# A change to a kernel

A Trainium2 kernel in raw Bass. Each change is traced through the code before it is run; then its result is given, and at the end why.

## The inputs

From the reference program:

~~~python
D_MODEL = 1024
BATCH = 1
SEQ = 512
DEPTH = 2
NSA_HEADS = 8
NSA_KV_HEADS = 2
NSA_GROUP = NSA_HEADS // NSA_KV_HEADS
HEAD_DIM = 64
ROPE_DIMS = HEAD_DIM // 4
ROPE_THETA = 500000.0
CMP_BLOCK = 32
CMP_STRIDE = 16
CMP_HIDDEN = 2 * HEAD_DIM
SLC_BLOCK = 64
SLC_TOPK = 16
WINDOW = 512
Q_BLOCK = 128
SLC_Q_CHUNK = 32
NSA_WIDTH = NSA_HEADS * HEAD_DIM
KV_WIDTH = NSA_KV_HEADS * HEAD_DIM
S5_WIDTH = 256
S5_GROUP_CH = 16
S5_GROUPS = S5_WIDTH // S5_GROUP_CH
S5_STATE = 64
N_BRANCHES = 2
N_EXPERT_GROUPS = 4
EXPERTS_PER_GROUP = 8
N_EXPERTS = N_EXPERT_GROUPS * EXPERTS_PER_GROUP
EXPERT_TOP_K = 2
EXPERT_FF = 512
MOE_BLOCK = 128
RMS_EPS = 1e-6
NEG_BIG = -1e30
IN_COLS = NSA_WIDTH + 6 * KV_WIDTH + 3 * NSA_HEADS + S5_WIDTH + N_BRANCHES * D_MODEL
kernel_name = 'hybrid_nsa_s5_hiermoe_trunk'
~~~

The reference program's inputs, by name, type and shape:

~~~text
x: float32 [1, 512, 1024]
positions: int32 [1, 512]
norm_mix: float32 [2, 1024]
norm_ffn: float32 [2, 1024]
w_in: float32 [2, 1024, 3608]
q_gain: float32 [2, 64]
k_gain: float32 [2, 64]
cmp_k_pos: float32 [2, 32, 64]
cmp_k_w1: float32 [2, 2048, 128]
cmp_k_w2: float32 [2, 128, 64]
cmp_v_pos: float32 [2, 32, 64]
cmp_v_w1: float32 [2, 2048, 128]
cmp_v_w2: float32 [2, 128, 64]
s5_a_re: float32 [2, 16, 64]
s5_a_im: float32 [2, 16, 64]
s5_log_dt: float32 [2, 16]
s5_b_re: float32 [2, 16, 64, 16]
s5_b_im: float32 [2, 16, 64, 16]
s5_c_re: float32 [2, 16, 16, 64]
s5_c_im: float32 [2, 16, 16, 64]
s5_d: float32 [2, 256]
s5_glu: float32 [2, 256, 512]
proj_nsa: float32 [2, 512, 1024]
proj_s5: float32 [2, 256, 1024]
w_out: float32 [2, 1024, 1024]
router_group: float32 [2, 1024, 4]
router_group_bias: float32 [2, 4]
router_expert: float32 [2, 1024, 32]
router_expert_bias: float32 [2, 32]
expert_gate: float32 [2, 32, 1024, 512]
expert_up: float32 [2, 32, 1024, 512]
expert_down: float32 [2, 32, 512, 1024]
~~~

## The kernel

This version passes the check below. Parts that the changes do not touch are left out, as marked.

~~~python
from contextlib import ExitStack
import itertools
import numpy as np
import concourse.bass as bass
from concourse import mybir
F32 = mybir.dt.float32
I32 = mybir.dt.int32
BF16 = mybir.dt.bfloat16
ALU = mybir.AluOpType
ACT = mybir.ActivationFunctionType
AX = mybir.AxisListType
P = 128
D = 1024
S = 512
NT = S // P
KD = D // P
# ... lines 17 to 21 left out
HALF = 8
# ... lines 23 to 29 left out
CH = 2 * SCH
NE = 32
# ... lines 32 to 39 left out
SCALE = DH ** -0.5
C_Q, C_KC, C_KS, C_G, C_U, C_GA, C_GS = 0, 512, 768, 1280, 1304, 1560, 2584
CW = 256
# ... lines 43 to 48 left out
GATES = [0, 1, 2, 3, 8, 9, 10, 11, 12, 13, 14, 15, 4, 5, 6, 7]
CHUNKS = ([("w_in", C_Q, KD, CW), ("w_in", C_Q + CW, KD, CW), ("w_in", C_KS, KD, CW), ("w_in", C_U, KD, CW),
           ("w_in", C_KC, KD, CW)]
          + [("w_in", C_GA + CW * (g // 2), KD, CW) for g in GATES[::2]]
# ... lines 53 to 60 stand in the diff
GROUPS += [x for t in range(NT) for x in (("tq", t), ("tk", t))]
GROUPS += [("hid", 0), ("hid", 1), ("cmp", 0), ("cmp", 1), ("tkc", 0)]
GIDX = {g: i for i, g in enumerate(GROUPS)}
# ... lines 64 to 88 stand in the diff
def head_cols(i):
    return slice((NCMP + 1) * i, (NCMP + 1) * (i + 1))
def first_tr(n):
    return sum(key_tiles(u) for u in UNITS[:n])
def copied(n, kt):
    return sum((key_tiles(u) + 1 - kt % 2) // 2 for u in UNITS[:n]) + kt // 2 + 1
def trunk(nc, a, out):
    with ExitStack() as ctx:
# ... lines 97 to 99 left out
        def sem(name, part="mix"):
            s = ctx.enter_context(nc.semaphore(name))
            if part:
                sems[part].append(s)
            return s
        x = sb("x", [P, NT, D])
        h = sb("h", [P, NT, D])
        hT = sb("hT", [P, KD, S])
        raw = h
# ... lines 109 to 113 left out
        def view(at_kb, *shape):
            n = int(np.prod(shape))
            v = arena[:, int(at_kb * KB):int(at_kb * KB) + n]
            names = "abcd"[:len(shape)]
            if len(shape) == 1:
                return v
            return v.rearrange(f"p ({' '.join(names)}) -> p {' '.join(names)}", **dict(zip(names, shape)))
# ... lines 121 to 125 left out
        KINDS = ("gate", "up", "down")
# ... lines 127 to 132 left out
        def by_halves(i, last):
            return i < 2 or (last and i >= LOADS - 4)
# ... lines 135 to 143 left out
        share = spare_slot[:, 0:NT * P].rearrange("p (t c) -> p t c", t=NT)
        share_b = spare_slot[:, NT * P:2 * NT * P].rearrange("p (t c) -> p t c", t=NT)
# ... lines 146 to 151 stand in the diff
        w_last = view(64, KD, CW + 24)
        k2 = view(76, 2, KVH + 1, S // 2)
        w1 = view(82, 2, 16, P)
        prob = view(76, 2, GRP, S)
        pT = view(92, 4, S)
        oT = view(100, GRP, S)
# ... lines 158 to 170 left out
        sT = view(110, 2, S)
        rot_c, rot_s = (view(114 + 4 * i, NST, S5J) for i in range(2))
        zval, zsig = (view(114 + 4 * i, 2, S) for i in range(2))
        gT = view(122, 2, S)
        sq = view(122, D)
        spare = spare_slot
        w_glu = spare[:, D:2 * D].rearrange("p (k n) -> p k n", k=2)
        bbt = spare[:, 2 * D:2 * D + 512].rearrange("p (i t c) -> p i t c", i=4, t=NST)
        sbm = spare[:, 2 * D + 512:2 * D + 768].rearrange("p (i t c) -> p i t c", i=2, t=NST)
        toep = spare[:, 0:D].rearrange("p (t i c) -> p t i c", t=NST, i=S5L)
# ... lines 181 to 186 stand in the diff
        rt = view(104.25, 8, NE)
        lg = view(105.25, NT, NR)
# ... lines 189 to 194 left out
        before = h[:, 2, 0:P]
# ... lines 196 to 214 left out
        cost = sb("cost", [P, 5, HALF])
# ... lines 216 to 252 left out
        bank = ctx.enter_context(nc.psum_tensor("bank", [P, 8, 512], F32))
# ... lines 254 to 267 left out
        ring_in = [sem(f"ring_in{i}") for i in range(NRING)]
# ... lines 269 to 274 left out
        for n in ("sums", "mean", "root", "h", "tr", "hT"):
# ... lines 276 to 291 left out
        y_done = sem("y_done")
        gelu_done = sem("gelu_done")
# ... lines 294 to 299 stand in the diff
        qk_ready = sem("qk_ready")
        kcn_ready = sem("kcn_ready")
# ... lines 302 to 366 left out
        def last_use(c):
            if c < 3:
# ... lines 369 to 377 stand in the diff
            def __call__(self, ins):
# ... lines 379 to 383 left out
            def do(self, ins):
                self(ins)
                self.sync()
# ... lines 387 to 402 left out
        def _(pool):
            n = [0]
            def step(ins):
# ... lines 406 to 438 left out
            with pool.Fori(0, DEPTH) as l:
# ... lines 440 to 448 left out
                def gather(idx):
                    pool.indirect_dma_start(xrow, None, x_rows[:, :], bass.IndirectOffsetOnAxis(ap=idx, axis=0),
                                            bounds_check=S - 1, oob_is_err=False).then_inc(rows_in, 16)
                def scatter(idx):
                    pool.indirect_dma_start(y_rows[:, :], bass.IndirectOffsetOnAxis(ap=idx, axis=0), yslot, None,
                                            bounds_check=2 * S - 1, oob_is_err=False).then_inc(y_out, 16)
# ... lines 455 to 490 left out
        def _(sp):
            sp.dma_start(x[:, 0, :], a["x"][0][0:P, :]).then_inc(x_tile[0], 16)
            with sp.Fori(0, DEPTH) as l:
                def small(s, dst, src):
                    sp.dma_start(dst, src, allow_slow_non_contiguous=True).then_inc(s, 16)
                def weights(c):
                    name, col, k, n = CHUNKS[c]
                    if chunk_before(c) is not None:
                        sp.wait_ge(*last_use(chunk_before(c)))
                    dst = ring[RING_AT[c]].rearrange("p (k n) -> p k n", k=k)
                    if name == "proj_nsa":
                        src = lay(name, l)[:, col:col + n].rearrange("(j g d) n -> j d g n", j=KVH, g=GRP)
                        for j in range(KVH):
                            for g in range(GRP):
                                sp.dma_start(dst[DH * j:DH * j + DH, g, :], src[j, :, g, :]).then_inc(ring_in[RING_AT[c]], 16)
                    else:
                        src = lay(name, l)[:, col:col + n].rearrange("(k p) n -> p k n", p=P)
                        sp.dma_start(dst, src).then_inc(ring_in[RING_AT[c]], 16)
# ... lines 509 to 513 left out
                wait_reg(sp, pe_left, l + 1)
# ... lines 515 to 545 left out
                for k in range(2):
                    sp.dma_start(rows[:, k, :], a["x"][0]).then_inc(y_blank, 16)
                for c in range(5, len(CHUNKS)):
                    weights(c)
                def load(i, pair, last=False):
                    w = a["expert_" + KINDS[i % 6 // 2]]
                    if by_halves(i % LOADS, last):
                        n = KD * FF // 2
                        src = w[bass.ds(l * NE + 2 * pair, 2), :, :].rearrange("o (p k) n -> p o (k n)", p=P)
                        d = sp.dma_start(half_of(i).rearrange("p e k n -> p e (k n)"), src[:, :, n * (i % 2):n * (i % 2) + n])
                    else:
                        src = w[bass.ds(l * NE + 2 * pair + i % 2, 1), :, :]
                        d = sp.dma_start(slot_of(i), src.rearrange("o (p k) n -> p (o k) n", p=P))
                    d.then_inc(slot_in[i % LOADS % NSLOT], 16)
                def freed(i):
                    return {"gate": gate_free, "up": up_free}[KINDS[i % 6 // 2]]
                sp.wait_ge(o_evac, 8)
                for c in range(2):
                    cols = slice(512 * c, 512 * c + 512)
# ... lines 565 to 570 stand in the diff
                for i in range(2, 7):
                    load(i, i // 6)
                sp.wait_ge(out_mm, 2 * NT - 1)
                load(7, 1)
                sp.wait_ge(out_mm, 2 * NT)
                leave(sp, left_mix)
                sp.wait_ge(x_out, 32 * NT)
                load(8, 1)
                sp.wait_ge(rows_in, 16)
                load(9, 1)
                sp.wait_ge(rounds_ready, 1)
                nb = sp.value_load(rounds[0:1, 0:1], min_val=1, max_val=MAXR)
                earlier = sp.value_load(rounds[0:1, 1:2], min_val=0, max_val=PAIRS * (MAXR - 1))
                def refill(j, base, pair, last=False):
                    i = j % LOADS
                    prev = last_load(i) if j >= LOADS else j - NSLOT
                    if KINDS[prev % 6 // 2] == "down":
                        wait_reg(sp, down_free, base + (prev // 6 + 1))
                    else:
                        done = prev % 2 + 1 if by_halves(prev, last) else 2
                        wait_reg(sp, freed(prev), base * 2 + (prev // 6 * 2 + done))
# ... lines 592 to 597 left out
                wait_reg(sp, up_free, earlier * 2 + 2 * (PAIRS - 1))
                wait_reg(sp, y_out, earlier * 16 + 16 * (PAIRS - 1))
# ... lines 600 to 602 left out
                wait_reg(sp, gate_free, earlier * 2 + 2 * PAIRS)
                leave(sp, left_exp)
            for t in range(NT):
                sp.wait_ge(x_tile[t], 16 * (DEPTH + 1))
                sp.dma_start(out[0][P * t:P * t + P, :], x[:, t, :]).then_inc(out_sem, 16)
            sp.wait_ge(out_sem, 16 * NT)
        N_S5_IN = 16 * (2 + 2 + 2 + 2 + 1)
        def ring_count(c):
            return sum(16 * HEADS if CHUNKS[i][0] == "proj_nsa" else 16 for i in range(c + 1) if RING_AT[i] == RING_AT[c])
        @block.tensor
        def _(pe):
            def chunk(c):
                pe.wait_ge(ring_in[RING_AT[c]], ring_count(c))
                return ring[RING_AT[c]].rearrange("p (k n) -> p k n", k=CHUNKS[c][2])
            def turn(t):
                pe.wait_ge(norm["mix", "h"], t + 1)
                for q in range(2):
                    i = 2 * t + q
                    if i >= 4:
                        pe.wait_ge(norm["mix", "hT"], i - 3)
# ... lines 623 to 626 left out
            def mm(dst, pairs, tap=None):
                for i, (w, m) in enumerate(pairs):
                    r = pe.matmul(dst, w, m, start=(i == 0), stop=(i == len(pairs) - 1))
                    if tap is not None and i >= len(pairs) - 4:
# ... lines 631 to 658 stand in the diff
                    pe.wait_ge(pj_evac, i - NBANK + 1)
                b = bank[:, i % NBANK, :]
                kind = g[0]
                if kind == "tok" and g[1] == 2:
                    pe.wait_ge(norm["mix", "hT"], 2 * g[2] + 2)
                if kind == "u":
                    w = chunk(3)
                    r = mm(b, [(w[:, k, P * g[1]:P * g[1] + P], hT[:, k, :]) for k in range(KD)])
                elif kind in ("kc", "vc"):
                    w = chunk(4)
                    o = P * (kind == "vc")
                    r = mm(b, [(w[:, k, o:o + P], hT[:, k, :]) for k in range(KD)], tap)
                elif kind == "tok" and g[1] == 5:
                    pe.wait_ge(last_in, 16)
                    r = mm(b[:, 0:CW + 24], [(hT[:, k, P * g[2]:P * g[2] + P], w_last[:, k, :]) for k in range(KD)])
                elif kind == "tok":
                    w = chunk(g[1] - 2)
                    r = mm(b[:, 0:CW], [(hT[:, k, P * g[2]:P * g[2] + P], w[:, k, :]) for k in range(KD)], tap)
                elif kind == "hid":
# ... lines 678 to 681 left out
                    for m in range(CSTR):
                        for c in range(2):
                            r = pe.matmul(bank[:, (i + c) % NBANK, 0:n * NCMP].rearrange("p (h c) -> p h c", h=n),
                                          w1[:, c, m, :], k2[:, c, :, m:m + CSTR // 2 * (NCMP - 1) + 1:CSTR // 2],
                                          start=(m == 0), stop=(m == CSTR - 1))
# ... lines 687 to 693 stand in the diff
                    pe.wait_ge(pj_evac, GIDX[("hid", g[1])] + 1)
                    if g[1] == 0:
# ... lines 696 to 703 left out
                elif kind == "tq":
# ... lines 705 to 708 left out
                elif kind == "tk":
# ... lines 710 to 717 left out
            def s5_step(g):
                kind = g[0]
# ... lines 720 to 735 left out
                elif kind == "s5k":
# ... lines 737 to 745 left out
                elif kind == "s5v":
# ... lines 747 to 749 left out
                    for i in range(2):
                        for t in range(NST):
                            r = pe.matmul(bank[:, S5B + 2 * i + t // 4, P * (t % 4):P * (t % 4) + P], s5in[:, i, t, :],
# ... lines 753 to 759 stand in the diff
                        cols = slice(S5J * i, S5J * i + S5J)
                        for part in range(3):
                            for j in range(4):
                                t = 4 * k + j
                                w = toep[:, t, i, :] if part == 0 else s5out[:, part - 1, t, i, :]
                                m = us5[:, t, :] if part == 0 else s5x[:, part - 1, t, :]
                                r = pe.matmul(bank[CH * j:CH * j + CH, S5B + k, cols], w, m,
# ... lines 767 to 774 stand in the diff
                if br == CMPB:
                    if n:
# ... lines 777 to 780 left out
                    pe.matmul(bank[:, 0, 0:P].rearrange("p (i c) -> p i c", i=4), ident_h[:, :],
                              cmpmask_h[:, qt, :].unsqueeze(1).broadcast_to([P, 4, NCMP + 1]), start=False, stop=True)                        .then_inc(score_done, 4)
                    return
                keys = kT[:, br - 1, 0:nk]
                for i in range(4):
                    g, j = 2 * gp + i // 2, i % 2
                    pe.wait_ge(exp_done, 4 * n if UNITS[n - 1][2] == CMPB and i == 0 else 4 * (n - 1) + i + 1)
                    rows = slice(DH * j, DH * j + DH)
# ... lines 789 to 792 left out
            def values(n):
# ... lines 794 to 806 left out
                def add_tile(kt):
# ... lines 808 to 812 left out
                    else:
                        for j in range(KVH):
                            v = raw[:, kt, 640 + 256 * (br - 1) + DH * j:640 + 256 * (br - 1) + DH * j + DH]
# ... lines 816 to 819 left out
                if br == CMPB and u >= 1:
                    pe.wait_ge(o_evac, u)
# ... lines 822 to 828 stand in the diff
                    if kt == 2 and nt == 4:
                        turn_tile(3)
                    add_tile(kt)
            def merge():
                ws = chunk(13)
                for m in range(KD):
                    wa = chunk(14 + m // 4)
# ... lines 836 to 873 left out
            def prefix(t):
                pe.wait_ge(member_ready, t + 1)
                dst = bank[:, 6 + t % 2, 64:64 + NE]
# ... lines 877 to 926 left out
            def experts(l):
# ... lines 928 to 936 left out
                def both(dst, moving, first, cols, n, half=None, second_half=None):
# ... lines 938 to 945 left out
                def pair(pp, base, last):
# ... lines 947 to 951 left out
                    def matrix(dst, first, free, second_half=None):
                        if by_halves(first, last):
                            for half in range(2):
                                landed(first + half)
                                both(dst, xg, first, slice(0, FF), KD, half, second_half).then_inc(free, 1)
                        else:
                            landed(first, first + 1)
                            both(dst, xg, first, slice(0, FF), KD, None, second_half).then_inc(free, 2)
# ... lines 960 to 978 left out
                    for rows in range(2) if last else (None,):
                        landed(*((6 * pp + 4, 6 * pp + 5) if rows is None else (6 * pp + 4 + rows,)))
                        for half in range(2):
                            if rows != 1:
                                wait_reg(pe, y_ready, it * 2 + (1 + half))
# ... lines 984 to 998 left out
                for t, half in NEAR:
                    by_products = l == DEPTH - 1 and t == NT - 1
                    if t == 0:
                        wait_reg(pe, y_ready, earlier * 2 + (2 * PAIRS + 1 + half))
# ... lines 1003 to 1021 left out
            for l in range(DEPTH):
# ... lines 1023 to 1036 left out
                pe.wait_ge(norm["mix", "hT"], 2 * NT)
# ... lines 1038 to 1047 left out
                    group(("tok", c, 3))
                s5_step(("s5v", 0))
# ... lines 1050 to 1056 stand in the diff
                group(("cmp", 1))
# ... lines 1058 to 1075 stand in the diff
                leave(pe, left_mix)
                enter(pe, exp_clear, l)
# ... lines 1078 to 1081 left out
        def _(act):
# ... lines 1083 to 1110 left out
            def evac(g):
# ... lines 1112 to 1114 left out
                kind = g[0]
# ... lines 1116 to 1126 left out
                elif kind == "tok":
                    if g[1] == 5:
                        act.activation(gsig[:, g[2], :], b[:, CW:CW + 24], ACT.Copy).then_inc(ng_copied, 1)
                    r = act.activation(raw[:, g[2], CW * (g[1] - 2):CW * (g[1] - 1)], b[:, 0:CW], ACT.Copy)
                elif kind == "hid":
                    act.activation(hb[:, g[1]:g[1] + 1], b[:, KVH * NCMP:KVH * NCMP + 1], ACT.Copy).then_inc(act_chain, 1)
# ... lines 1133 to 1135 left out
                elif kind == "cmp":
                    if g[1] == 0:
                        r = act.activation(kcraw[0:NCMP, :], b[0:NCMP, 0:P], ACT.Copy)
                    else:
                        act.wait_ge(kv_zero, 2)
                        for i in range(4):
                            o = DH * (i % 2)
                            r = act.activation(vcs[head_cols(i), i // 2, o:o + DH][0:NCMP], b[head_cols(i), 0:DH][0:NCMP], ACT.Copy)
                elif kind == "tq":
                    r = act.activation(qT[:, :, P * g[1]:P * g[1] + P], b.rearrange("p (g t) -> p g t", g=GRP), ACT.Copy,
                                       scale=-SCALE)
                elif kind == "tk":
                    r = act.activation(kT[:, :, P * g[1]:P * g[1] + P],
                                       b[:, 0:2 * P].rearrange("p (g t) -> p g t", g=2), ACT.Copy)
                elif kind == "tkc":
                    for hh in range(KVH):
                        rows = slice(DH * hh, DH * hh + DH)
                        r = act.activation(kcT[rows, hh, 0:NCMP], b[rows, 0:NCMP], ACT.Copy)
                r.then_inc(pj_evac, 1)
            def qk_roots(t):
# ... lines 1156 to 1164 stand in the diff
                    r = act.activation(zval[:, m, :], bank[:, FB, :], ACT.Copy, scale=0.5)
# ... lines 1166 to 1171 stand in the diff
            def gelus(k):
                act.wait_ge(y_done, k + 1)
                act.activation(gT[:, k, :].rearrange("p (c i) -> p i c", i=S5L),
                               bank[:, S5B + k, :].rearrange("p (i c) -> p i c", i=S5L), ACT.Gelu_apprx_tanh)\
                   .then_inc(gelu_done, 1)
            def exp(n, i):
                qt, gp, br = UNITS[n]
# ... lines 1179 to 1185 left out
                act.activation(p, s, ACT.Exp, scale=-1.0,
                               bias=nbias[:, n % 2, i:i + 1], accum_out=rsum[:, n % 2, i:i + 1])\
                   .then_inc(exp_done, 1)
            def evac_prob(n, kt):
                w = P if UNITS[n][2] == CMPB else 4 * P
# ... lines 1191 to 1194 left out
                act.activation(pT[:, c % 4, 0:w], bank[:, 4, 0:w], ACT.Copy).then_inc(evac_act, 1)
# ... lines 1196 to 1210 left out
            for l in range(DEPTH):
# ... lines 1212 to 1223 left out
                if l == 0:
                    act.wait_ge(rope_angle, 2)
                    act.activation(sint[:, :, :], ang, ACT.Sin).then_inc(rope_done, 1)
                    act.activation(cost[:, :, :], angc, ACT.Sin).then_inc(rope_done, 1)
# ... lines 1228 to 1237 left out
                evac(("u", 1))
                qk_roots(1)
# ... lines 1240 to 1278 stand in the diff
                        if i == 1 and key_tiles(UNITS[n]) > 2:
# ... lines 1280 to 1287 stand in the diff
                act.wait_ge(r_exp_in, 1)
                act.activation(rs[:, 8:12, :].rearrange("p g t -> p t g"), lg[:, :, 0:4], ACT.Exp).then_inc(r_exp, 1)
# ... lines 1290 to 1296 left out
                with act.Fori(0, nb * PAIRS) as it:
                    wait_reg(act, gate_free, it * 2 + 2)
                    act.activation(hid, bank[:, 2, :], ACT.Silu, scale=slot_root).then_inc(silu_done, 1)
                    wait_reg(act, at_done, it + 1)
                    act.activation(actT.rearrange("p a b -> p (a b)"), bank[:, 6, :], ACT.Copy).then_inc(at_ready, 1)
                    wait_reg(act, half_done, it + 1)
                    wait_reg(act, yslot_free, it + 1)
                    act.activation(yslot[:, 0:512], bank[:, 4, :], ACT.Copy).then_inc(y_ready, 1)
                    wait_reg(act, down_free, it + 1)
                    act.activation(yslot[:, 512:1024], bank[:, 5, :], ACT.Copy).then_inc(y_ready, 1)
                leave(act, left_exp)
        @block.vector
        def _(dve):
# ... lines 1310 to 1316 left out
            def reduce_angle(link, src, k, sin_in, cos_in, last):
# ... lines 1318 to 1325 left out
                TS(cos_in, cos_in, PI_MAX, -PI_MAX, ALU.min, ALU.max).then_inc(last, 1)
                TS(sin_in, sin_in, PI_MAX, -PI_MAX, ALU.min, ALU.max).then_inc(last, 1)
# ... lines 1328 to 1358 left out
            def copy_turned(t):
                if t == 0:
                    dve.wait_ge(gain_in, 16)
                for i in range(2 * t, 2 * t + 2):
                    q = i % 2
                    dve.wait_ge(norm["mix", "tr"], i + 1)
                    TT(hT[:, 4 * q:4 * q + 4, P * t:P * t + P], bank[:, 4 + i % 4, :].rearrange("p (k t) -> p k t", k=4),
                       bc(g_mix[:, 4 * q:4 * q + 4], P), ALU.mult).then_inc(norm["mix", "hT"], 1)
            for l in range(DEPTH):
# ... lines 1368 to 1454 left out
                def turned(x, rows, col, slot):
                    n = int(np.prod(x.shape[1:-1]))
                    x1, x2 = x[..., 0:HALF], x[..., HALF:2 * HALF]
# ... lines 1458 to 1524 left out
                def place_taps():
                    dve.wait_ge(taps_done, 1)
                    for i in range(S5L):
                        for b in range(i, S5L):
                            d = b - i
                            dst = toep[CH * (S5L - 1 - i):CH * (S5L - i), :, b, :]
# ... lines 1531 to 1553 left out
                def chunk_scan():
# ... lines 1555 to 1563 left out
                    do(TT(w[2], w[2], w[3], ALU.subtract))
                    for t in range(NST):
                        dec = decay[:, t:t + 1].broadcast_to([P, S5J])
# ... lines 1567 to 1575 left out
                    TT(s5x[:, 0, :, 1:S5J], s5w[0][:, :, 0:n], s5w[2][:, :, 0:n], ALU.subtract).then_inc(states_ready, 1)
                    dve.wait_ge(states_ready, 1)
# ... lines 1578 to 1585 stand in the diff
                do(TT(K3, K3, mid(k_gain[0:NCMP, :], 2), ALU.mult))
                rope([(K3, 0)], slice(0, NCMP), NT)
# ... lines 1588 to 1595 stand in the diff
                    qt, gp, br = UNITS[n]
                    nk = P * (qt + 1)
# ... lines 1598 to 1607 left out
                def weigh(n):
                    qt, gp, br = UNITS[n]
# ... lines 1610 to 1628 left out
                        dve.wait_ge(pv_done, c - 3)
                    dve.tensor_copy(pT[:, c % 4, :], bank[:, 5, :]).then_inc(evac_dve, 1)
# ... lines 1631 to 1646 stand in the diff
                    TT(mergedT[:, m, :], gates[:, m, :], gates[:, 8 + m, :], ALU.add).then_inc(merged, 1)
                V = lambda i: rs[:, i, :]
# ... lines 1649 to 1653 left out
                def rstd(t):
# ... lines 1655 to 1658 left out
                    dve.reciprocal(row_root[:, t, :], stat[:, 2, t:t + 1].broadcast_to([P, NROOT])).then_inc(norm["ffn", "rstd"], 1)
# ... lines 1660 to 1786 left out
                late = Chain(dve, exp_chain)
# ... lines 1788 to 1806 left out
                def add_near(t):
                    if l + 1 < DEPTH or t < NT - 1:
                        dve.wait_ge(comb_step, 2 * t + 2)
                    dve.wait_ge(y_near, NEAR.index((t, 1)) + 1)
# ... lines 1811 to 1864 left out
~~~

## The check

Each version is built for the chip and then run in the instruction-level simulator with its race detector on. The run must end, and the outputs must be finite and agree with the reference within bounds. A version can fail by a data race, a semaphore race, a deadlock, NaN or inf, wrong values, a read of memory that it has not written, or a refusal by the build. The simulator fills memory that was never written with NaN and refuses most reads of bytes that still belong to an earlier tile.

## Change 1, to the kernel above

~~~diff
--- before.py
+++ after.py
@@ -53,8 +53,13 @@
           + [("proj_s5", 0, 2, D), ("proj_nsa", 0, 4, 512), ("proj_nsa", 512, 4, 512)])
 NRING = 4
 KEEP = (4, 3, 6)
-RING_AT = [0, 1, 2] + [3, 3] + [(c + 2) % NRING for c in range(5, len(CHUNKS))]
+PLAIN = 2
+FAST = 8 - PLAIN
+C_FAST = 5 + PLAIN
+RING_AT = [0, 1, 2] + [3, 3] + [3, 2] + [0, 2] * (FAST // 2) + [1, 0, 2]
 def chunk_before(c):
+    if c == C_FAST + FAST:
+        return c - 2
     return max((i for i in range(c) if RING_AT[i] == RING_AT[c]), default=None)
 TOKS = [[("tok", c, t) for c in range(2, 6)] for t in range(NT)]
 GROUPS = TOKS[0] + TOKS[1] + [("u", 0), ("u", 1)] + TOKS[2] + [("kc", 0), ("vc", 0)] + TOKS[3]
@@ -64,25 +69,36 @@
 NBANK = 3
 S5B = 3
 FB = 7
-FILL = [("gate", i) for i in GATES[:8]] + [("z", m) for m in range(4)] + [("gate", i) for i in GATES[8:]]
+STAGES = ((1, 6), (2, 7), (4, 5), (3,))
+FILL = [("gate", i) for i in GATES[:2 * PLAIN]]
+FAST_STAGES = [("fast", j, s) for j in range(FAST) for s in range(4)]
+FILL += FAST_STAGES[:18] + [("z", 0)] + FAST_STAGES[18:20] + [("z", m) for m in range(1, 4)] + FAST_STAGES[20:]
 FIDX = {g: i for i, g in enumerate(FILL)}
-FLEN = [KD if g[0] == "gate" else 2 for g in FILL]
-FILL_AHEAD = 52
-FILLED = FILL_AHEAD // KD
+def fill_cost(g):
+    return 2 * KD if g[0] == "gate" else 4 if g[0] == "z" else KD // 2 * len(STAGES[g[2]])
+FILLED = 2 * PLAIN + 5
+FILL_AHEAD = sum(fill_cost(g) for g in FILL[:FILLED])
 CMPB, SLC, WIN = range(3)
 UNITS = [(qt, gp, br) for qt in range(NT) for gp in range(GRP // 2) for br in range(3)]
-FILL_AT = [5, 4, 3, 2]
+FILL_LAST = 2
+FILL_AT = [8, 6, 2, 6, 6, 6,
+           2, 6, 6, 6, 2, 6,
+           6, 2, 6, 2, 2, 2,
+           2, 6, 2, 2, 2, 2]
 NEAR = [(t, half) for t in range(4) for half in range(2)]
 NEAR_BANK = [4, 0, 6, 2]
 def fill_steps():
-    at = itertools.accumulate(x for u in UNITS for x in (FILL_AT[u[0]] - 1, 1))
-    at = list(at)
-    ends = [sum(FLEN[:i + 1]) - FILL_AHEAD for i in range(len(FILL))]
+    at = list(itertools.accumulate(x for n in FILL_AT for x in (n, FILL_LAST)))
+    ends = [e - FILL_AHEAD for e in itertools.accumulate(fill_cost(g) for g in FILL)]
     return [next((n for n, d in enumerate(at) if d >= e), len(at)) for e in ends]
 FILL_STEP = fill_steps()
 GATE_S5_AT = FILL_STEP[FIDX[("z", 3)]] // 2 + 1
+BY_ACT = {g: i + 1 for i, g in enumerate(g for g in FILL if g[0] != "fast")}
+BY_DVE = {g: i + 1 for i, g in enumerate(FAST_STAGES)}
 def fills_ending(step):
-    return [i for i in range(FILLED, len(FILL)) if FILL_STEP[i] == step]
+    return [g for i, g in enumerate(FILL) if i >= FILLED and FILL_STEP[i] == step]
+def tanh_at(step):
+    return [j for j in range(FAST) if FILL_STEP[FIDX[("fast", j, 3)]] + 2 == step]
 def key_tiles(unit):
     qt, gp, br = unit
     return 1 if br == CMPB else qt + 1
@@ -146,6 +162,8 @@
         diag = spare_slot[:, 3 * NT * P:3 * NT * P + 2 * P].rearrange("p (k c) -> p k c", k=2)
         shareT = spare_slot[:, 2 * NT * P:3 * NT * P].rearrange("p (t c) -> p t c", t=NT)
         ring = [view(8 * i, KD * CW) for i in range(NRING)]
+        fast_w = [view(16 * i, KD, CW) for i in range(2)]
+        fast_s = [[view(16 * i + 8 + 2 * k, KD // 2, P) for k in range(3)] for i in range(2)]
         gates = view(32, 16, S)
         qT = view(64, GRP, S)
         kT = view(72, 2, S)
@@ -181,6 +199,7 @@
         cT = spare[:, 2 * D + 768:2 * D + 1280].rearrange("p (i k n) -> p i k n", i=2, k=2)
         dmat = spare[:, 2 * D + 1280:2 * D + 1536].rearrange("p (t c) -> p t c", t=NST)
         rtmp = spare[:, 2 * D:2 * D + 384].rearrange("p (i g d) -> p i g d", i=4, g=12)
+        fast_u = spare[:, 2432:2432 + S]
         gsig = spare[:, 3840:3840 + 24 * NT].rearrange("p (t n) -> p t n", t=NT)
         w_o = view(64, 2, KD, 512)
         xT = view(96, 2, KD, P)
@@ -294,6 +313,10 @@
         sT_ready = sem("sT_ready")
         fill_done = sem("fill_done")
         fill_evac = sem("fill_evac")
+        half_sum = sem("half_sum")
+        w_sums = sem("w_sums")
+        h_sums = sem("h_sums")
+        gate_ready = sem("gate_ready")
         gsig_ready = sem("gsig_ready")
         qk_mean = sem("qk_mean")
         qk_root = sem("qk_root")
@@ -369,9 +392,29 @@
                 return pj_done, GIDX[("tok", c + 2, NT - 1)] + 1
             if c < 5:
                 return pj_done, GIDX[[("u", 1), ("vc", 0)][c - 3]] + 1
-            if c < 13:
+            if c < C_FAST:
                 return fill_done, FIDX[("gate", GATES[2 * (c - 5) + 1])] + 1
+            if c < C_FAST + FAST:
+                return fill_done, FIDX[("fast", c - C_FAST, 3)] + 1
             return merge_mm, KD // 2 if c == 14 else KD
+        LOW, HIGH = slice(0, KD // 2), slice(KD // 2, KD)
+        EARLY, LATE = slice(0, S // 2), slice(S // 2, S)
+        def fast_weights(j):
+            w, (s1, s2, s4) = fast_w[j % 2], fast_s[j % 2]
+            one, two = slice(0, P), slice(P, 2 * P)
+            return dict(a11=w[:, LOW, one], a12=w[:, HIGH, one], a21=w[:, LOW, two], a22=w[:, HIGH, two],
+                        s1=s1, s2=s2, s3=w[:, LOW, two], s4=s4)
+        def fast_tokens():
+            t4 = raw[:, :, 512:1024].rearrange("p t (b x d) -> p t b x d", b=2, x=2)[:, :, :, 0, :]
+            return dict(b11=hT[:, LOW, EARLY], b12=hT[:, LOW, LATE], b21=hT[:, HIGH, EARLY], b22=hT[:, HIGH, LATE],
+                        t1=raw[:, :, 0:256], t2=raw[:, :, 256:512], t3=hT[:, LOW, LATE], t4=t4)
+        FACTORS = {1: ("a11", "b11"), 6: ("s2", "t2"), 2: ("a12", "b21"), 7: ("s3", "t3"), 5: ("s1", "t1"),
+                   4: ("a22", "t4"), 3: ("s4", "b22")}
+        def fast_gates(j):
+            return GATES[2 * (PLAIN + j)]
+        def fast_bank(n):
+            half = slice(0, S // 2) if n in (1, 2, 4) else slice(S // 2, S)
+            return bank[:, FB, half]
         class Chain:
             def __init__(self, eng, s):
                 self.eng, self.s, self.n = eng, s, 0
@@ -565,6 +608,7 @@
                     sp.dma_start(w_o[:, c], lay("w_out", l)[:, cols].rearrange("(k p) n -> p k n", p=P))\
                       .then_inc(w_o_in[c], 16)
                 sp.wait_ge(sT_ready, 2)
+                sp.wait_ge(half_sum, len(BY_DVE))
                 for i in range(2):
                     load(i, 0)
                 sp.wait_ge(merged, KD)
@@ -631,28 +675,52 @@
                         s5_step(("s5k", tap + i - (len(pairs) - 4)))
                 return r
             filled = [0, 0]
-            def fill(n, one_group=False):
-                for left in range(n, 0, -1):
+            def filled_before(i):
+                g = FILL[i - 1]
+                if i and g[0] == "fast":
+                    pe.wait_ge(half_sum, BY_DVE[g])
+                elif i:
+                    pe.wait_ge(fill_evac, BY_ACT[g])
+            def fast_product(j, n, k):
+                if n == 1 and k == 0:
+                    chunk(C_FAST + j)
+                elif n == 6 and k == 0:
+                    pe.wait_ge(h_sums, 2)
+                    pe.wait_ge(w_sums, 4 * j + 2)
+                elif n == 7 and k == 0:
+                    pe.wait_ge(h_sums, 4)
+                    pe.wait_ge(w_sums, 4 * j + 3)
+                elif n == 3 and k == 0:
+                    pe.wait_ge(w_sums, 4 * j + 4)
+                a, b = FACTORS[n]
+                dst, w, h = fast_bank(n), fast_weights(j)[a][:, k, :], fast_tokens()[b][:, k]
+                if n == 4:
+                    dst = dst.rearrange("p (b d) -> p b d", b=2)
+                return pe.matmul(dst, w, h, start=(n in (1, 7, 4) and k == 0), stop=(k == KD // 2 - 1))
+            def fill(cost):
+                while cost > 0 and filled[0] < len(FILL):
                     i, k = filled
-                    if i == len(FILL):
-                        return 0
-                    if one_group and k == 0 and left < n:
-                        return left
-                    kind, m = FILL[i]
-                    if k == 0 and i:
-                        pe.wait_ge(fill_evac, i)
-                    if kind == "gate":
-                        w = chunk(5 + GATES.index(m) // 2)
-                        lhs, rhs = w[:, k, P * (m % 2):P * (m % 2) + P], hT[:, k, :]
+                    kind, m = FILL[i][:2]
+                    if k == 0:
+                        filled_before(i)
+                    if kind == "fast":
+                        stage = STAGES[FILL[i][2]]
+                        r = fast_product(m, stage[k // (KD // 2)], k % (KD // 2))
+                        each = 1
                     else:
-                        pe.wait_ge(gelu_done, 2)
-                        lhs, rhs = w_glu[:, k, P * m:P * m + P], gT[:, k, :]
-                    last = k == FLEN[i] - 1
-                    r = pe.matmul(bank[:, FB, :], lhs, rhs, start=(k == 0), stop=last)
+                        if kind == "gate":
+                            w = chunk(5 + GATES.index(m) // 2)
+                            lhs, rhs, n = w[:, k, P * (m % 2):P * (m % 2) + P], hT[:, k, :], KD
+                        else:
+                            pe.wait_ge(gelu_done, 2)
+                            lhs, rhs, n = w_glu[:, k, P * m:P * m + P], gT[:, k, :], 2
+                        r = pe.matmul(bank[:, FB, :], lhs, rhs, start=(k == 0), stop=(k == n - 1))
+                        each = 2
+                    last = (k + 1) * each == fill_cost(FILL[i])
                     if last:
                         r.then_inc(fill_done, 1)
                     filled[:] = [i + 1, 0] if last else [i, k + 1]
-                return 0
+                    cost -= each
             def group(g, tap=None):
                 i = GIDX[g]
                 if i >= NBANK:
@@ -687,7 +755,7 @@
                             if m == CSTR - 1 and c == 0:
                                 r.then_inc(pj_done, 1)
                         if m % 4 < 3:
-                            fill(1)
+                            fill(2)
                     r.then_inc(pj_done, 1)
                     return
                 elif kind == "cmp":
@@ -753,7 +821,7 @@
                                           us5[:, t, :], start=True, stop=True)
                             if i == 1 and t == NST - 1:
                                 r.then_inc(chunk_done, 1)
-                            fill(1)
+                            fill(2)
                 else:
                     pe.wait_ge(states_ready, 2)
                     for k, i in [(s // S5L, s % S5L) for s in range(g[1], g[2])]:
@@ -767,8 +835,8 @@
                                               start=(part == 0), stop=(part == 2))
                             if i == S5L - 1 and part == 2:
                                 r.then_inc(y_done, 1)
-                            if part < 2 or i % 2 == 0:
-                                fill(1)
+                            if part < 2 or i == 0:
+                                fill(2)
             def scores(n):
                 qt, gp, br = UNITS[n]
                 nk = NCMP if br == CMPB else P * (qt + 1)
@@ -822,7 +890,7 @@
                 if n == 0:
                     pe.wait_ge(gelu_done, 2)
                 turn_tile(0)
-                fill(1)
+                fill(FILL_LAST)
                 for kt in range(1, min(nt, 3)):
                     turn_tile(kt)
                 for kt in range(nt):
@@ -1050,7 +1118,7 @@
                 for t in range(NT):
                     group(("tq", t))
                     group(("tk", t))
-                    fill(1)
+                    fill(2)
                 group(("hid", 0))
                 s5_step(("s5y", 0, 1))
                 group(("cmp", 0))
@@ -1058,18 +1126,16 @@
                 s5_step(("s5y", 1, S5L))
                 group(("tkc", 0))
                 s5_step(("s5y", S5L, 2 * S5L))
-                assert filled == [FILLED, FILL_AHEAD % KD]
+                assert filled == [FILLED, 0]
                 pe.wait_ge(pj_evac, len(GROUPS))
                 pe.wait_ge(gelu_done, 1)
                 scores(0)
                 for n in range(len(UNITS)):
-                    rest = fill(FILL_AT[UNITS[n][0]] - 1, one_group=True)
+                    fill(FILL_AT[n])
                     if n + 1 < len(UNITS):
                         scores(n + 1)
-                    fill(rest)
                     values(n)
-                fill(FLEN[0] * len(FILL))
-                pe.wait_ge(fill_evac, len(FILL))
+                fill(2 * KD * len(FILL))
                 pe.wait_ge(sT_ready, 2)
                 merge()
                 project_out_and_route()
@@ -1156,9 +1222,9 @@
                 cols = slice(16 * t, 16 * t + 16) if t < NT else slice(64, 66)
                 act.wait_ge(qk_mean, t + 1)
                 act.activation(qstat[:, 2, cols], qstat[:, 1, cols], ACT.Sqrt).then_inc(qk_root, 1)
-            def evac_fill(i):
-                act.wait_ge(fill_done, i + 1)
-                kind, m = FILL[i]
+            def evac_fill(g):
+                kind, m = g[:2]
+                act.wait_ge(fill_done, FIDX[g] + 1)
                 if kind == "gate":
                     r = act.activation(gates[:, m, :], bank[:, FB, :], ACT.Tanh, scale=0.5)
                 elif m < 2:
@@ -1166,6 +1232,17 @@
                 else:
                     r = act.activation(zsig[:, m - 2, :], bank[:, FB, :], ACT.Tanh, scale=0.5)
                 r.then_inc(fill_evac, 1)
+            def tanh_fast(j):
+                act.wait_ge(half_sum, BY_DVE[("fast", j, 3)])
+                for k in range(2):
+                    g = gates[:, fast_gates(j) + k, :]
+                    act.activation(g, g, ACT.Tanh, scale=0.5).then_inc(gate_ready, 1)
+            def evac_fills(step):
+                for g in fills_ending(step):
+                    if g in BY_ACT:
+                        evac_fill(g)
+                for j in tanh_at(step):
+                    tanh_fast(j)
             def table_of(function, n):
                 act.activation(hb[:, 0:1], some[:, :], function).then_inc(act_chain, 1)
                 act.wait_ge(act_chain, n)
@@ -1240,39 +1317,33 @@
                 for g in TOKS[2] + [("kc", 0), ("vc", 0)] + TOKS[3]:
                     evac(g)
                 qk_roots(2)
-                evac_fill(0)
+                evac_fill(FILL[0])
                 qk_roots(3)
                 act.wait_ge(ng_copied, NT)
                 act.activation(gsig.rearrange("p t n -> p (t n)"), gsig.rearrange("p t n -> p (t n)"), ACT.Tanh, scale=0.5)\
                    .then_inc(gsig_ready, 1)
-                evac_fill(1)
+                evac_fill(FILL[1])
                 for t in range(NT):
                     evac(("tq", t))
                     evac(("tk", t))
                 for i in range(2, 4):
-                    evac_fill(i)
+                    evac_fill(FILL[i])
                 evac(("hid", 0))
                 evac(("hid", 1))
                 evac(("cmp", 0))
                 evac(("cmp", 1))
                 qk_roots(NT)
-                table_of(ACT.Tanh, 3)
+                table_of(ACT.Gelu_apprx_tanh, 3)
                 act.wait_ge(states_ready, 2)
-                evac_fill(4)
                 gelus(0)
                 evac(("tkc", 0))
-                table_of(ACT.Tanh, 4)
-                evac_fill(5)
-                table_of(ACT.Gelu_apprx_tanh, 5)
                 gelus(1)
                 for i in range(4):
                     exp(0, i)
                 for n in range(len(UNITS)):
-                    for i in fills_ending(2 * n):
-                        evac_fill(i)
+                    evac_fills(2 * n)
                     evac_prob(n, 0)
-                    for i in fills_ending(2 * n + 1):
-                        evac_fill(i)
+                    evac_fills(2 * n + 1)
                     for i in range(4):
                         if n + 1 < len(UNITS):
                             exp(n + 1, i)
@@ -1280,8 +1351,8 @@
                             evac_prob(n, 2)
                     if UNITS[n][2] == WIN:
                         evac_heads(n)
-                for i in fills_ending(2 * len(UNITS)):
-                    evac_fill(i)
+                for step in range(2 * len(UNITS), 2 * len(UNITS) + 3):
+                    evac_fills(step)
                 enter(act, exp_clear, l)
                 for t in range(NT):
                     ffn_norm(t)
@@ -1578,8 +1649,63 @@
                     link(TT(w[0], w[3], rc, ALU.mult))
                     do(TT(w[2], w[1], rs_, ALU.mult))
                     TT(s5x[:, 1, :, 1:S5J], s5w[0][:, :, 0:n], s5w[2][:, :, 0:n], ALU.add).then_inc(states_ready, 1)
+                def token_sums(*which):
+                    b = fast_tokens()
+                    for n in which:
+                        if n == 3:
+                            dve.wait_ge(fill_done, 2 * PLAIN)
+                        if n in (2, 4):
+                            dve.wait_ge(h_sums, n // 2)
+                        out_, x1, x2 = {1: ("t1", "b12", "b11"), 2: ("t2", "b22", "t1"), 4: ("t4", "b21", "t2"),
+                                        3: ("t3", "b22", "b12")}[n]
+                        x1, x2 = b[x1], b[x2]
+                        if n == 4:
+                            x1, x2 = (y.rearrange("p k (b d) -> p k b d", b=2) for y in (x1, x2))
+                        TT(b[out_], x1, x2, ALU.subtract).then_inc(h_sums, 1)
+                def weight_sum(j, n):
+                    w = fast_weights(j)
+                    if n == 1:
+                        c = C_FAST + j
+                        dve.wait_ge(ring_in[RING_AT[c]], ring_count(c))
+                    if n in (2, 4):
+                        dve.wait_ge(w_sums, 4 * j + n - 1)
+                    if n == 4:
+                        dve.wait_ge(w_sums, 4 * j + 2)
+                    out_, x1, x2, op = {1: ("s1", "a21", "a22", ALU.add), 2: ("s2", "s1", "a11", ALU.subtract),
+                                        3: ("s3", "a11", "a21", ALU.subtract), 4: ("s4", "a12", "s2", ALU.subtract)}[n]
+                    TT(w[out_], w[x1], w[x2], op).then_inc(w_sums, 1)
+                def half_sums(j, s):
+                    m = fast_gates(j)
+                    both = bank[:, FB, :]
+                    dve.wait_ge(fill_done, FIDX[("fast", j, s)] + 1)
+                    if s:
+                        dve.wait_ge(half_sum, 4 * j + s)
+                    if s == 0:
+                        r = TT(fast_u[:, LATE], both[:, EARLY], both[:, LATE], ALU.add)
+                    elif s == 1:
+                        r = TT(gates[:, m, :], fast_u, both, ALU.add)
+                    elif s == 2:
+                        r = TT(gates[:, m + 1, :].rearrange("p (h t) -> p h t", h=2),
+                               gates[:, m, LATE].unsqueeze(1).broadcast_to([P, 2, S // 2]),
+                               both.rearrange("p (h t) -> p h t", h=2), ALU.add)
+                    else:
+                        r = TT(gates[:, m, LATE], fast_u[:, LATE], both[:, LATE], ALU.add)
+                    r.then_inc(half_sum, 1)
+                    if j + 1 < FAST:
+                        weight_sum(j + 1, s + 1)
+                def add_fills(step):
+                    for g in fills_ending(step):
+                        if g in BY_DVE:
+                            half_sums(*g[1:])
                 dve.wait_ge(pj_done, GIDX[("tk", NT - 1)] + 1)
                 chunk_scan()
+                do(dve.memset(fast_u[:, EARLY], 0.0))
+                token_sums(1, 2)
+                weight_sum(0, 1)
+                weight_sum(0, 2)
+                weight_sum(0, 3)
+                weight_sum(0, 4)
+                token_sums(4, 3)
                 sums_qk(NT)
                 K3 = kcn[0:NCMP, :].rearrange("p (g d) -> p g d", d=DH)
                 do(TT(K3, kcraw[0:NCMP, :].rearrange("p (g d) -> p g d", d=DH), bc(qstat[0:NCMP, 0, 64:66], DH), ALU.mult))
@@ -1588,8 +1714,10 @@
                 dve.sem_inc(kcn_ready, 1)
                 dve.wait_ge(gsig_ready, 1)
                 do(TS(gsig, gsig, 1.0, 0.5, ALU.add, ALU.mult))
+                for j, s in ((0, 0), (0, 1), (0, 2), (0, 3), (1, 0)):
+                    half_sums(j, s)
                 def gate_s5():
-                    dve.wait_ge(fill_evac, FIDX[("z", 3)] + 1)
+                    dve.wait_ge(fill_evac, BY_ACT[("z", 3)])
                     for m in range(2):
                         STT(sT[:, m, :], zsig[:, m, :], 1.0, zval[:, m, :], ALU.add, ALU.mult).then_inc(sT_ready, 1)
                 def maximum(n, i):
@@ -1631,16 +1759,21 @@
                 for i in range(4):
                     maximum(0, i)
                 for n in range(len(UNITS)):
+                    add_fills(2 * n)
                     weigh(n)
                     for i in range(4):
                         if n + 1 < len(UNITS):
                             maximum(n + 1, i)
                         if i % 2 and key_tiles(UNITS[n]) > i:
                             evac_prob(n, i)
+                    add_fills(2 * n + 1)
                     if n == GATE_S5_AT:
                         gate_s5()
+                add_fills(2 * len(UNITS))
                 for m in range(KD):
                     dve.wait_ge(merge_mm, m + 1)
+                    if m % 2 == 0:
+                        dve.wait_ge(gate_ready, 2 * max(m // 2 + 1, m + 1 if m >= 4 else 0))
                     o = 2 * (m % 2)
                     link(STT(gates[:, m, :], gates[:, m, :], 1.0, bank[:, o, :], ALU.add, ALU.mult))
                     do(STT(gates[:, 8 + m, :], gates[:, 8 + m, :], 1.0, bank[:, o + 1, :], ALU.add, ALU.mult))
~~~

### Trace

1. The hunks, in order.
   - Constants: `RING_AT` becomes 0,1,2,3,3,3,2,0,2,0,2,0,2,1,0,2. `C_FAST`=7, `FAST`=6. `FILL` holds 4 gates, 24 fast stages and 4 z groups. There are new costs and a per-unit `FILL_AT`.
   - Views: `fast_w` at 0 and 16 KB, `fast_s` at 8 and 24 KB, `fast_u` in `spare`.
   - Semaphores: `half_sum`, `w_sums`, `h_sums`, `gate_ready`.
   - Helpers: `last_use` and the Winograd factor tables.
   - SP: waits `half_sum` 24 before expert loads.
   - PE: new `fill`; `fill(2)` at the call sites; the final `fill_evac` wait is removed.
   - ACT: `evac_fill` by group, `tanh_fast`, and table-load changes.
   - DVE: `token_sums`, `weight_sum`, `half_sums`, `add_fills`, and a `gate_ready` wait in the merge loop.

2. Ring slots. Chunk 7 follows chunk 0, 8 follows 6, 9 follows 7, 14 follows 11 and 15 follows 12. Chunk 13 goes to slot 1, whose bytes hold `fast_s[0]`. Its special predecessor is 11, so it waits for ("fast", 4, 3), the last user of that even-side scratch. `fast_s[1]` covers 24 to 30 KB, over chunk 5. It is first written in `half_sums(0, 0)`, after `fill_done` 5, when the four plain gates are finished. The slots close.

3. Does the prefill count match `assert filled == [FILLED, 0]`? The first nine costs are 4·16 + 8+8+8+4 + 8 = 100. The `s5v` loop gives 2·8 fills (the taps of the bank index imply eight t values), tq/tk 4 and hid 12. `s5y` gives 8·2 plus 2 for i==0, which is 18. That is 50 calls of cost 2, or 100. All costs are even, so no overshoot occurs. It closes.

4. Winograd algebra. `s1`=a21+a22, `s2`=s1−a11, `s3`=a11−a21, `s4`=a12−s2. The token sums are `t1`=b12−b11, `t2`=b22−t1, `t3`=b22−b12 and `t4`=b21−t2, with the sign of P4 turned.
   - Stage 0 leaves P1 in the early half and P6 in the late half; `fast_u` late becomes P1+P6.
   - Stage 1 leaves P1+P2 and P7; gate m gets C11 and U3.
   - Stage 2 leaves −P4 and P5; gate m+1 gets C21 and C22.
   - Stage 3 adds P3 to P5, and gate m late becomes C12.

   The algebra closes.

5. Written bits in bank 7. `start=(n in (1, 7, 4) and k == 0)` clears the whole bank's bits, as the Trainium skill's PSUM page states. Product 6 follows 1's start and overwrites. Product 2 accumulates before 7's start, and 7 then overwrites the late half while early data stays. Product 5 overwrites after 4's start, and 3 accumulates onto 5. The z groups enter after stage (4,1) and after (4,3), and the next fast stage begins with a start in each case. This closes.

6. Operand legality of `TT(fast_u[:, LATE], both[:, EARLY], both[:, LATE], ALU.add)`. Both inputs are `bank[:, FB, :]`, that is, PSUM. The PSUM page of the Trainium skill says that a VectorE instruction may take at most one tensor input from PSUM, and that the second reads as zeros with no error reported. On the chip, P6 would be lost from U2. Whether the builder refuses this or the simulator models it is not shown by the printed lines. It stays open as a possible H or F.

7. Token buffers. `t1` and `t2` take raw columns 0 to 511 (q); `t4` takes 512:640 and 768:896 (the k columns). Values are read from 640 and 896, so they survive. `dve.wait_ge(pj_done, GIDX[("tk", NT - 1)] + 1)` orders the transposes first. `t3` overwrites `hT[:, LOW, LATE]` after `dve.wait_ge(fill_done, 2 * PLAIN)`, so the plain gates have read it. `t2` waits `h_sums` 1 and `t4` waits 2. PE waits `h_sums` 2 for product 6 and 4 for product 7, and products 4 and 5 follow. Closed.

8. Weight sums. `s3` overwrites a21 after sum 1 is known complete through sum 2's wait. PE waits 4j+2, 4j+3 and 4j+4. A reload of chunk 9 waits for ("fast", 0, 3), whose product 3 waited for `w_sums` 4, so DVE's reads are finished too. `fast_u` covers elements 2432 to 2943, over `bbt`, `sbm` and `cT`; their last readers are left out. Expert loads wait for `half_sum` 24.

9. Can PE and DVE block each other during the units? At step 2n PE may wait for a half sum. DVE issues `add_fills(2 * n)` before `weigh(n)`, and `maximum(n, i)` needed only scores issued earlier and exps that `weigh(n - 1)` had already waited for. A `fill(FILL_LAST)` of cost 2 cannot both end one stage and start another. Stage (0,1) waits for `half_sum` 1, and DVE reaches that after the compressed-key work, which depends on PE groups issued earlier. No cycle appears here.

10. Do the tanh calls all occur? `tanh_at` fires at `FILL_STEP + 2`. Fast chunk 0 ends within the prefill, so its step is 0 and its tanh is at 2. The latest possible end is step 48, whose tanh is at 50, inside `range(48, 51)`. Each step is visited once, so each of six j fires once. `tanh_fast` runs `for k in range(2)` and increments `gate_ready` each time. The total per layer is 12, and no other printed line increments it.

11. The merge wait: `dve.wait_ge(gate_ready, 2 * max(m // 2 + 1, m + 1 if m >= 4 else 0))` for even m. The fast pairs in order are gates 8/9, 10/11, 12/13, 14/15, 4/5 and 6/7.
    - m=0: max(1, 0), waits 2. Gates 8 and 9 are pair 0, as needed.
    - m=2: max(2, 0), waits 4. Pair 1, as needed.
    - m=4: max(3, 5), waits 10. Gates 4 and 5 are pair 4, as needed.
    - m=6: max(4, 7), waits 14. Gates 6 and 7 are pair 5, which needs 12.

    The value 14 exceeds the 12 increments that exist in layer 0.

12. Could anything raise it to 14? The next layer's tanh calls lie beyond this layer's merge: PE's output projection, routing and `leave` need `merged`, which DVE produces in this loop. SP also holds at `sp.wait_ge(merged, KD)`. DVE stops at m=6 with `merged` at 6 at most, so the next layer's gates are never reached. The wait cannot be met on any schedule.

13. Weighing. The m=6 wait for 14 against 12 increments is certain in layer 0 and independent of timing. The two-PSUM-input add of step 6 would come earlier only if the builder refuses it, or would show as wrong values only if the run ended, and the run does not end. The forecast is a hang in the merge.

Verdict before the run: it deadlocks (chance of passing: 3 in 100).

### Result

The version was refused by the build.

~~~text
AssertionError: tensor_tensor: in0 and in1 cannot both be in PSUM; an instruction reads at most one non-scalar input from PSUM (copy one to SBUF first)
  line 1995, in kernel: trunk(nc, aps, out)
  line 1379, in trunk: @block.vector
  line 1718, in _: half_sums(j, s)
  line 1684, in half_sums: r = TT(fast_u[:, LATE], both[:, EARLY], both[:, LATE], ALU.add)
~~~

## Trying a fix

Step 6 found this: `in0` and `in1` are `both[:, EARLY]` and `both[:, LATE]` at line 1684, reached from 1718. One half needs an ordered SBUF copy, and `fast_u[:, LATE]` can hold it. Step 11's separate wait for 14 is corrected to 12.

~~~diff
--- before.py
+++ after.py
@@ -1682,5 +1682,6 @@
                         dve.wait_ge(half_sum, 4 * j + s)
                     if s == 0:
-                        r = TT(fast_u[:, LATE], both[:, EARLY], both[:, LATE], ALU.add)
+                        do(dve.tensor_copy(fast_u[:, LATE], both[:, EARLY]))
+                        r = TT(fast_u[:, LATE], fast_u[:, LATE], both[:, LATE], ALU.add)
                     elif s == 1:
                         r = TT(gates[:, m, :], fast_u, both, ALU.add)
@@ -1774,5 +1775,5 @@
                     dve.wait_ge(merge_mm, m + 1)
                     if m % 2 == 0:
-                        dve.wait_ge(gate_ready, 2 * max(m // 2 + 1, m + 1 if m >= 4 else 0))
+                        dve.wait_ge(gate_ready, 2 * max(m // 2 + 1, m // 2 + 3 if m >= 4 else 0))
                     o = 2 * (m % 2)
                     link(STT(gates[:, m, :], gates[:, m, :], 1.0, bank[:, o, :], ALU.add, ALU.mult))
~~~

The add now has one PSUM input, and `do` should complete the copy before it; only the add raises `half_sum`, so PE keeps the bank intact until both finish. The merge waits become 2, 4, 10 and 12, within the 12 increments. The chain gains six increments a layer, likely counted by its own object. Left-out readers under `fast_u` and the activation-table order remain risks, but no printed line shows a further fault. Chance of passing: 71 in 100.

The patched version stopped with an error in the simulator.

~~~text
RuntimeError: I-1759: start=False matmul into bank outside an open accumulation group in that PSUM bank (none started, already stopped, or the data belongs to another group): missing start=True?
~~~

### A second try, on top of the first

The refusal of two PSUM inputs is gone, and another fault it hid now shows. The message names a `start=False` matmul without an open group. `fast_product` stops every product at `k == KD // 2 - 1` but starts only 1, 7 and 4. Product 6 follows 1's stop, 2 follows 6's, 5 follows 4's and 3 comes after 5's, all with `start=False`; the first reached, likely `I-1759`, is 6 of stage 0. Every product can be its own group, as the printed `s5v` products sharing a bank are, if no sum crosses a stop. So `fast_u` must carry product 1 to stage 1 and product 5 to stage 3. Holding groups open would instead have DVE read the bank inside one.

~~~diff
--- before.py
+++ after.py
@@ -697,5 +697,5 @@
                 if n == 4:
                     dst = dst.rearrange("p (b d) -> p b d", b=2)
-                return pe.matmul(dst, w, h, start=(n in (1, 7, 4) and k == 0), stop=(k == KD // 2 - 1))
+                return pe.matmul(dst, w, h, start=(k == 0), stop=(k == KD // 2 - 1))
             def fill(cost):
                 while cost > 0 and filled[0] < len(FILL):
@@ -1682,9 +1682,10 @@
                         dve.wait_ge(half_sum, 4 * j + s)
                     if s == 0:
-                        do(dve.tensor_copy(fast_u[:, LATE], both[:, EARLY]))
-                        r = TT(fast_u[:, LATE], fast_u[:, LATE], both[:, LATE], ALU.add)
+                        do(dve.tensor_copy(fast_u[:, EARLY], both[:, EARLY]))
+                        r = TT(fast_u[:, LATE], fast_u[:, EARLY], both[:, LATE], ALU.add)
                     elif s == 1:
                         r = TT(gates[:, m, :], fast_u, both, ALU.add)
                     elif s == 2:
+                        do(TT(fast_u[:, LATE], fast_u[:, LATE], both[:, LATE], ALU.add))
                         r = TT(gates[:, m + 1, :].rearrange("p (h t) -> p h t", h=2),
                                gates[:, m, LATE].unsqueeze(1).broadcast_to([P, 2, S // 2]),
@@ -1701,5 +1702,4 @@
                 dve.wait_ge(pj_done, GIDX[("tk", NT - 1)] + 1)
                 chunk_scan()
-                do(dve.memset(fast_u[:, EARLY], 0.0))
                 token_sums(1, 2)
                 weight_sum(0, 1)
~~~

Each product now starts and stops its own sum; a later start clears bits but not the other half's data. Stage 1 adds P1 and P2 through `fast_u`, stage 2 adds P5 to P1+P6, and stage 3 adds P3, so all four quarters keep their terms. Each `do` completes before the increment of `half_sum`. Left-out readers under `fast_u`, the activation tables and faults later in the run remain the risk. Chance of passing: 73 in 100.

The patched version passed the check.

The run confirms the three repairs together: the SBUF staging, the `gate_ready` count and separate product groups. No run tested the count alone, and the patched version was not run on a chip. It cures the faults for the check, and gives up summing products 1 with 2 and 5 with 3 in PSUM. The first try's "no printed line shows a further fault" was false: the printed `fast_product` shows the `start` and `stop` flags.

## Why change 1 failed

The build enforces the limit of one PSUM tensor input that the PSUM page of the Trainium skill states for VectorE. Before the change, the printed fills reached SBUF through `evac_fill`, whose ACT copies and tanhs each read one PSUM view, so no instruction added two parts of bank 7.

A second rule showed in the simulator: for these products, a matmul with `start=False` needs an accumulation group still open in its bank. The change gave each product its own stop but opened groups only at products 1, 7 and 4. This rule is separate from the written bits. The same page says that `last_mm` has no observable effect on hardware, and a product without a start overwrites where the bit is clear and adds where it is set. By those bits the flags of the change formed the intended sums, as step 5 traced, so the separate groups of the second try answer the simulator's rule and not a fault traced for a chip. Once each product starts its own group, a later start clears bits and leaves the other half's data, so no sum may depend on a bit set before it.

On a chip. The build refuses this version, so no program exists and nothing reaches a chip.

The trace in hindsight. Step 6 quoted the very line and the very rule, then left the matter open as "a possible H or F". Step 13 said that the add would come earlier if the builder refuses it, but ranked the hang first. The printed lines did not show whether the builder tests the rule, but the breach was certain, and "a refusal by the build" comes before any instruction executes.

Step 5 followed the written bits and ended with "This closes". It did not set `stop=(k == KD // 2 - 1)` beside the starts: product 2 resumes product 1's sum after a stop, and 6, 5 and 3 also arrive with no group open. The first try's run exposed this.

Steps 11 and 12 stand by recount: at `m` = 6 the wait was for 14, against 6·2 = 12 increments of `gate_ready` per layer. That hang was not run, because the build refused the version and the first try already corrected the count. The patched version waits for 2, 4, 10 and 12.

To carry over. When a change adds or alters a VectorE instruction with two tensor inputs, resolve each input view to its memory and refuse a pair that both lie in PSUM. Rank such a breach of a written operand rule ahead of faults that need the program to run. For each matmul with `start=False`, also look for the group it continues and check that a `start=True` opened it and no `stop=True` has closed it; following the written bits alone does not settle this.
